# A change to a kernel

A Trainium2 kernel in Tile. Each change is traced through the code before it is run; then its result is given, and at the end why.

## The inputs

From the reference program:

~~~python
D_MODEL = 1024
BATCH = 1
SEQ = 256
DEPTH = 2
GRID_W = 64
CTX_LEN = 256
ROPE_BASE = 10000.0
N_MOD = 6
MLA_HEADS = 8
MLA_Q_RANK = 256
MLA_KV_RANK = 128
MLA_NOPE = 64
MLA_ROPE = 32
MLA_V = 64
MLA_SCALE = (MLA_NOPE + MLA_ROPE) ** -0.5
Q_BLOCK = 128
RET_HEADS = 8
RET_DK = 64
RET_DV = 64
RET_CHUNK = 128
DN_HEADS = 8
DN_DK = 128
DN_DV = 128
DN_CONV = 5
DN_CHUNK = 64
PEER_HEADS = 8
PEER_KEYS = 128
PEER_N = PEER_KEYS * PEER_KEYS
PEER_QDIM = 256
PEER_TOPK = 16
PEER_BLOCK = 128
DEEPNORM_ALPHA = (2 * DEPTH) ** 0.25
DEEPNORM_BETA = (8 * DEPTH) ** -0.25
N_EVEN = (DEPTH + 1) // 2
N_ODD = DEPTH // 2
AR_SIZES = (MLA_Q_RANK, MLA_KV_RANK, MLA_ROPE, RET_HEADS * RET_DK, RET_HEADS * RET_DK, RET_HEADS * RET_DV, RET_HEADS * RET_DV)
AR_IN = MLA_Q_RANK + MLA_KV_RANK + MLA_ROPE + 2 * RET_HEADS * RET_DK + 2 * RET_HEADS * RET_DV
AR_OUT = MLA_HEADS * MLA_V + RET_HEADS * RET_DV
DN_IN = 2 * DN_HEADS * DN_DK + 2 * DN_HEADS * DN_DV + 4 * DN_HEADS
~~~

The reference program's inputs, by name, type and shape:

~~~text
x: float32 [1, 256, 1024]
c: float32 [1, 1024]
ctx: float32 [1, 256, 1024]
c_ctx: float32 [1024]
ada_w: float32 [2, 1024, 6144]
ada_b: float32 [2, 6144]
ln1_g: float32 [2, 1024]
ln1_b: float32 [2, 1024]
ln2_g: float32 [2, 1024]
ln2_b: float32 [2, 1024]
ar_w_in: float32 [1, 1024, 2464]
mla_q_norm: float32 [1, 256]
mla_w_uq: float32 [1, 256, 768]
mla_kv_norm: float32 [1, 128]
mla_w_ukv: float32 [1, 128, 1024]
ret_gn_g: float32 [1, 512]
ar_w_out: float32 [1, 1024, 1024]
dn_w_in: float32 [1, 1024, 4128]
dn_conv: float32 [1, 5, 3072]
dn_a_log: float32 [1, 2, 8]
dn_dt_bias: float32 [1, 2, 8]
dn_norm_g: float32 [1, 128]
dn_w_out: float32 [1, 1024, 1024]
peer_w_q: float32 [2, 1024, 2048]
peer_k1: float32 [2, 8, 128, 128]
peer_k2: float32 [2, 8, 128, 128]
peer_u: float32 [2, 16384, 1024]
peer_v: float32 [2, 16384, 1024]
~~~

## The kernel

This version passes the check below. Parts that the changes do not touch are left out, as marked.

~~~python
# ... lines 1 to 6 stand in the diff
from concourse import mybir
F32 = mybir.dt.float32
F32R = mybir.dt.float32r
F16 = mybir.dt.float16
I32 = mybir.dt.int32
U32 = mybir.dt.uint32
AF = mybir.ActivationFunctionType
ALU = mybir.AluOpType
AX = mybir.AxisListType
PSUM = bass.MemoryType.PSUM
DRAM = bass.MemoryType.DRAM
P = 128
D = 1024
KD = D // P
T = 256
NTB = T // P
T2 = 2 * T
ALPHA = math.sqrt(2.0)
MLA_SCALE = 96.0 ** -0.5
NH = 8
NE = 128
TOPK = 16
OH = 16
WG = 32
# ... lines 31 to 36 stand in the diff
def _consts():
    c = {}
    c["ident"] = np.eye(P, dtype=np.float32)
    def rope(dim):
        n = dim // 4
        inv = 10000.0 ** (-np.arange(n, dtype=np.float64) / n)
        row = np.repeat(np.arange(T // 64), 64).astype(np.float64)
        col = np.tile(np.arange(64), T // 64).astype(np.float64)
        ang = np.concatenate([row[:, None] * inv, col[:, None] * inv], axis=-1)
        return np.cos(ang).T, np.sin(ang).T
    cos, sin = rope(32)
    cosf = np.concatenate([cos, cos])
    sinf = np.concatenate([-sin, sin])
    qt = np.zeros((P, 2 * T))
    qt[:64] = 1.0
    qt[64:96, :T] = 1.0
    qt[64:96, T:] = cosf
    qt[96:, T:] = sinf
    c["ropeq"] = qt.astype(np.float32)
    kt = np.zeros((P, 2 * T))
    kt[64:, :T] = 1.0
    kt[0:32, T:] = kt[32:64, T:] = sinf
    kt[64:96, T:] = kt[96:, T:] = cosf
    c["ropek"] = kt.astype(np.float32)
    cos, sin = rope(64)
    c["rcos"] = np.tile(np.concatenate([cos, cos]), (2, 1)).astype(np.float32)
    c["rsin"] = np.tile(np.concatenate([-sin, sin]), (2, 1)).astype(np.float32)
    perm = np.zeros((P, P), np.float32)
    for m in range(P):
        perm[(m // 64) * 64 + (m % 64 + 32) % 64, m] = 1.0
    c["perm"] = perm
    lg = np.log1p(-np.exp2(-5.0 - np.arange(NH)))[:, None, None]
    t = np.arange(T, dtype=np.float64)
    dself = np.exp(np.abs(t[None, :] - t[:, None])[None] * lg) * 0.125
    dctx = (np.exp((T + t[None, :] - t[:, None])[None] * lg) + np.exp((T - t[None, :] + t[:, None])[None] * lg)) * 0.125
    def lay(d):
        return np.ascontiguousarray(d.reshape(NH, NTB, P, T).transpose(0, 2, 1, 3)).astype(np.float32)
    c["dself"], c["dctx"] = lay(dself), lay(dctx)
    blk = np.zeros((P, P), np.float32)
    blk[:64, :64] = blk[64:, 64:] = 1.0 / 64
    c["blk"] = blk
    half = np.zeros((P, 2), np.float32)
    half[:64, 0] = half[64:, 1] = 1.0
    c["half"] = half
    i = np.arange(P)
    c["gt"] = (i[:, None] > i[None, :]).astype(np.float32)
    c["le"] = (i[:, None] <= i[None, :]).astype(np.float32)
    c["lt"] = (i[:, None] < i[None, :]).astype(np.float32)
    c["ge"] = (i[:, None] >= i[None, :]).astype(np.float32)
    q = i // 32
    c["own"] = (q[:, None] == np.arange(4)[None, :]).astype(np.float32)
    c["par"] = (q[:, None] % 2 == np.arange(2)[None, :]).astype(np.float32)
    c["nxt"] = np.stack([(q[:, None] + s == np.arange(4)[None, :]) & (q[:, None] % 2 == (1 - s) // 2) for s in (1, -1)], 1).astype(np.float32)
    return c
SMALL = {"ident": [P], "gt": [P], "le": [P], "lt": [P], "ge": [P], "own": [4], "par": [2], "nxt": [2, 4], "half": [2],
         "ada_c": [2, 6, KD], "ln_c": [2, 2, 2, KD], "q_norm": [2], "kv_norm": [1], "gn_g": [4],
         "dn_conv": [24, 5], "dn_al": [16], "dn_dt": [16], "dn_ng": [1]}
def _kmaj(w):
    k, n = w.shape
    return np.ascontiguousarray(w.reshape(k // P, P, n).transpose(1, 0, 2))
def _chunks(w):
    k, n = w.shape
    return np.ascontiguousarray(w.reshape(k // P, P, n // P, P).transpose(2, 1, 0, 3))
def _bcast(v):
    return np.ascontiguousarray(np.broadcast_to(v[None, :], (P, v.shape[0])))
def _cols(v):
    return np.ascontiguousarray(v.reshape(-1, P).T)
def layout(i):
    i = {k: np.asarray(v) for k, v in i.items()}
    a = {}
    x = np.concatenate([i["ctx"][0], i["x"][0]])
    a["x"] = np.ascontiguousarray(x.reshape(4, P, D).transpose(1, 0, 2))
    a["xT"] = _kmaj(np.ascontiguousarray(x.T))
    a["cc"] = np.ascontiguousarray(np.stack([_cols(i["c_ctx"]), _cols(i["c"][0])], -1))
    a["c_row"] = np.ascontiguousarray(np.broadcast_to(np.stack([i["c_ctx"], i["c"][0]]), (P, 2, D)))
    a["ada_w"] = np.ascontiguousarray(i["ada_w"][0, :, :2 * D].reshape(KD, P, 4, 512).transpose(2, 1, 0, 3))
    a["ada_t"] = np.ascontiguousarray(i["ada_w"].transpose(0, 2, 1).reshape(2, 6, KD, P, D))
    a["ada_c"] = np.ascontiguousarray(i["ada_b"].reshape(2, 6, KD, P).transpose(3, 0, 1, 2))
    for n in ("ln1_g", "ln1_b", "ln2_g", "ln2_b"):
        a[n] = np.stack([_bcast(i[n][l]) for l in range(2)])
    a["ln_c"] = np.ascontiguousarray(np.stack([np.stack([np.stack([_cols(i[f"ln{w}_{z}"][l]) for z in "gb"], 1) for w in (1, 2)], 1) for l in range(2)], 1))
    w = i["ar_w_in"][0]
    kr = w[:, 384:416]
    sw = np.concatenate([kr[:, 16:], kr[:, :16]], 1)
    wt = np.concatenate([w[:, :384], sw, sw, kr, kr, w[:, 416:1440], w[:, 1952:2464]], 1)
    a["ar_in"] = _chunks(wt)
    a["ar_rv"] = _kmaj(w[:, 1440:1952])
    uq = i["mla_w_uq"][0].reshape(256, NH, 96)
    r = uq[:, :, 64:]
    uq = np.concatenate([uq, r[:, :, 16:], r[:, :, :16]], -1)
    a["uq"] = _kmaj(uq.reshape(256, NH * P))
    ukv = i["mla_w_ukv"][0]
    a["uk"] = np.ascontiguousarray(ukv)
    a["uv"] = np.ascontiguousarray(ukv.reshape(P, NH, P)[:, :, 64:].reshape(P, 512))
    a["q_norm"] = _cols(i["mla_q_norm"][0])
    a["kv_norm"] = _cols(i["mla_kv_norm"][0])
    a["gn_g"] = _cols(i["ret_gn_g"][0])
    a["ar_out"] = _kmaj(i["ar_w_out"][0])
    w = i["dn_w_in"][0]
    a["dn_in"] = _chunks(w[:, :4096])
    a["dn_ab"] = _kmaj(w[:, 4096:])
    a["dn_conv"] = np.ascontiguousarray(i["dn_conv"][0].reshape(5, 24, P).transpose(2, 1, 0))
    a["dn_al"] = _bcast(i["dn_a_log"][0].reshape(16))
    a["dn_dt"] = _bcast(i["dn_dt_bias"][0].reshape(16))
    a["dn_ng"] = _cols(i["dn_norm_g"][0])
    a["dn_out"] = _kmaj(i["dn_w_out"][0])
    a["p_wq"] = np.stack([_chunks(i["peer_w_q"][l]) for l in range(2)])
    k12 = np.stack([i["peer_k1"], i["peer_k2"]], 2)
    a["p_k"] = np.ascontiguousarray(k12.transpose(0, 4, 1, 2, 3).reshape(2, P, 16, P))
    a["p_u"] = np.ascontiguousarray(i["peer_u"].reshape(2, NE, P, KD, P).transpose(0, 1, 4, 3, 2))
    a["p_v"] = np.ascontiguousarray(i["peer_v"].reshape(2, NE, P, D))
    a.update(_consts())
    a["small"] = np.concatenate([a.pop(n).reshape(P, -1) for n in SMALL], 1)
    return a
def weave(*gens, until=None, steps=1):
    live = list(gens)
    while live:
        for g in list(live):
            if next(g, live) is live:
# ... lines 156 to 170 stand in the diff
    def tile(self, shape, dtype, tag=None, **kw):
        pool, tag, bufs = self.other.get(tag, (self.pool, tag, kw.pop("bufs", None)))
        return pool.tile(shape, dtype, tag=tag, **{**kw, "bufs": bufs})
class Model:
    def __init__(self, nc, tc, a, dbg=None):
        self.nc, self.tc, self.a = nc, tc, a
        self.dbg = dbg or (lambda *x: None)
        self.n = 0
    def pool(self, es, name, bufs=1, space=None, side="left"):
        kw = {} if space is None else {"space": space}
        return es.enter_context(self.tc.tile_pool(name=name, bufs=bufs, side=side, reuse_waits="tile", **kw))
    def mm(self, out, l, r, start=True, stop=True):
        self.nc.tensor.matmul(out, l, r, start=start, stop=stop)
    def mm3(self, out, ls, rs, start, stop):
        m = self.mm
        m(out, ls[0], rs[0], start, False)
        m(out, ls[0], rs[1], False, False)
        m(out, ls[1], rs[0], False, stop)
    def split(self, pool, x, shape, tag, bufs=None, eng=None, hi_eng="act"):
        nc = self.nc
        self.n += 1
        hi = pool.tile(shape, F32R, tag=tag + "h", name=f"{tag}h{self.n}", bufs=bufs)
        lo = pool.tile(shape, F32R, tag=tag + "l", name=f"{tag}l{self.n}", bufs=bufs)
        if hi_eng == "act":
            nc.scalar.activation(hi, x, AF.Copy)
        else:
            nc.vector.tensor_copy(hi, x)
        (eng or nc.vector).tensor_sub(lo, x, hi.bitcast(F32))
        return hi, lo
    def consts(self, es):
        nc = self.nc
        p = self.const = self.pool(es, "const")
        small = p.tile([P, sum(int(np.prod(s)) for s in SMALL.values())], F32, name="small")
        nc.sync.dma_start(small, self.a["small"])
        self.c, at = {}, 0
        for n, s in SMALL.items():
            v = small[:, at:at + int(np.prod(s))]
            at += int(np.prod(s))
            if len(s) > 1:
                names = [f"d{i}" for i in range(len(s))]
                v = v.rearrange(f"p ({' '.join(names)}) -> p {' '.join(names)}", **dict(zip(names, s)))
            self.c[n] = v
        ones = p.tile([P, P], F32, name="c_ones")
        nc.vector.memset(ones, 1.0)
        self.c["ones"] = ones
        it = p.tile([P, P], F16, name="c_iota")
        nc.gpsimd.iota(it, pattern=[[1, P]], base=0, channel_multiplier=0, allow_small_or_imprecise_dtypes=True)
        self.c["iota"] = it
        for nm, v in (("e5", 1e-5), ("e6", 1e-6)):
            t = p.tile([P, 1], F32, name="c_" + nm)
            nc.vector.memset(t, v)
            self.c[nm] = t
        self.mod = {}
        for l in range(2):
            for m in range(6):
                self.mod[l, m] = p.tile([P, KD, 2], F32, name=f"mod{l}{m}")
    def ada_first(self, pool, ps, xT):
        nc = self.nc
        cc = pool.tile([P, KD, 2], F32, name="cc")
        nc.sync.dma_start(cc, self.a["cc"])
        nc.scalar.activation(cc, cc, AF.Silu)
        for m in range(2):
            rows = pool.tile([2, D], F32, tag="adar", name=f"adar{m}", bufs=1)
            for h in range(2):
                g = 2 * m + h
                o = ps.tile([P, 512], F32, tag="ps", name=f"adap{g}")
                for k0 in range(0, KD, 4):
                    w = pool.tile([P, 4, 512], F32, tag="adaw", name=f"adaw{g}{k0}", bufs=3)
                    nc.sync.dma_start(w, self.a["ada_w"][g, :, k0:k0 + 4, :])
                    for k in range(4):
                        self.mm(o[:2, :], cc[:, k0 + k, :], w[:, k, :], k0 + k == 0, k0 + k == KD - 1)
                nc.scalar.copy(rows[:, h * 512:(h + 1) * 512], o[:2, :])
                nc.scalar.dma_start(xT[:, 2 * g:2 * g + 2, :], self.a["xT"][:, 2 * g:2 * g + 2, :])
            o = ps.tile([P, KD, 2], F32, tag="ps", name=f"adat{m}")
            for k in range(KD):
                self.mm(o[:, k, :], rows[:, k * P:(k + 1) * P], self.c["ident"][:2, :2])
            b = self.c["ada_c"][:, 0, m, :].unsqueeze(2).broadcast_to([P, KD, 2])
            nc.vector.scalar_tensor_tensor(self.mod[0, m], o, float(m), b, ALU.add, ALU.add)
    def silu_rows(self, pool):
        t = pool.tile([P, 2, D], F32, name="c_row")
        self.nc.gpsimd.dma_start(t, self.a["c_row"])
        self.nc.scalar.activation(t, t, AF.Silu)
        self.crow = t
    def ada_unit(self, pool, l, m, k, streams):
        nc = self.nc
        self.n += 1
        w = pool.tile([P, D], F32, tag="adat", name=f"adat{l}{m}{k}", bufs=2)
        nc.sync.dma_start(w, self.a["ada_t"][l, m, k])
        for s in streams:
            j = pool.tile([P, D], F16, tag="adaj", name=f"adaj{l}{m}{k}{s}", bufs=1)
            acc = self.mod[l, m][:, k, s:s + 1]
            nc.vector.tensor_tensor_reduce(j, w, self.crow[:, s, :], op0=ALU.mult, op1=ALU.add, scale=1.0, scalar=self.c["ada_c"][:, l, m, k:k + 1], accum_out=acc)
            if m in (1, 4):
                nc.vector.tensor_scalar_add(acc, acc, 1.0)
    def gate_row(self, pool, ps, l, m, s):
        nc = self.nc
        t = pool.tile([P, D], F32, name=f"gate{l}{m}{s}")
        for h in range(2):
            o = ps.tile([P, 512], F32, tag="ps", name=f"adag{l}{m}{s}{h}")
            for k in range(4):
                self.row_bcast(pool, o[:, k * P:(k + 1) * P], self.mod[l, m][:, h * 4 + k, s:s + 1])
            nc.scalar.copy(t[:, h * 512:(h + 1) * 512], o)
        return t
    def row_bcast(self, pool, out, col):
        self.n += 1
        g = pool.tile([P, P], F32, tag="gcol", name=f"gcol{self.n}", bufs=3)
        self.nc.vector.tensor_scalar_mul(g, self.c["ones"], col)
        self.mm(out, g, self.c["ident"])
    def rstd(self, out, x, scale, eps):
        self.nc.scalar.activation(out, x, AF.Sqrt, bias=self.c[eps][:x.shape[0], :], scale=scale)
        self.nc.vector.reciprocal(out, out)
    def rstd_steps(self, pool, out, x, scale, eps, tag):
        nc, V = self.nc, self.nc.vector
        self.n += 1
        a, y, z = (pool.tile(out.shape, F32, tag=tag + n, name=f"{tag}{n}{self.n}", bufs=2) for n in "ayz")
# ... lines 286 to 293 stand in the diff
    def norm_rows(self, pool, l, which, tag=None):
        rows = []
        for z in "gb":
            t = pool.tile([P, D], F32, name=f"l{z}{l}{which}", **({"tag": tag, "bufs": 2} if tag else {}))
            self.nc.gpsimd.dma_start(t, self.a[f"ln{which}_{z}"][l])
            rows.append(t)
        return rows
    def gates(self, pool, ps, l, which, streams):
        return {s: self.gate_row(pool, ps, l, 2 if which == 1 else 5, s) for s in streams}
    def norm(self, pool, x, ys, gate, z=None):
        nc = self.nc
        self.n += 1
        n = self.n
        t = pool.tile([P, D], F32, tag="lnz", name=f"lnz{n}", bufs=2)
        st = pool.tile([P, 2, 6], F32, tag="lnst", name=f"lnst{n}", bufs=2)
        for h in range(2):
            sl = slice(h * 512, (h + 1) * 512)
            nc.vector.tensor_mul(t[:, sl], ys[h], gate[:, sl])
            if z is None:
                nc.vector.scalar_tensor_tensor(t[:, sl], x[:, sl], ALPHA, t[:, sl], ALU.mult, ALU.add)
            else:
                nc.vector.tensor_add(t[:, sl], t[:, sl], z[:, sl])
            nc.vector.bn_stats(st[:, h, :], t[:, sl])
        mv = pool.tile([P, 2], F32, tag="lnmv", name=f"lnmv{n}", bufs=2)
        nc.vector.bn_aggr(mv, st)
        rs = pool.tile([P, 2], F32, tag="lnrs", name=f"lnrs{n}", bufs=2)
        self.rstd(rs[:, :1], mv[:, 1:2], 1.0, "e5")
        nc.vector.scalar_tensor_tensor(rs[:, 1:], mv[:, 0:1], -1.0, rs[:, :1], ALU.mult, ALU.mult)
        nc.scalar.activation(x, t, AF.Identity, bias=rs[:, 1:], scale=rs[:, :1])
    def affine(self, eng, x, rows):
        eng.tensor_mul(x, x, rows[0])
        eng.tensor_add(x, x, rows[1])
    def modulate(self, pool, ps, l, m, x, s, hs, i0, ln):
        nc = self.nc
        sl = slice(i0 * P, (i0 + 2) * P)
        g, b = (self.c["ln_c"][:, ln[0], ln[1] - 1, z, :] for z in range(2))
        sc = pool.tile([P, KD], F32, tag="msc", name=f"msc{l}{m}{s}", bufs=2)
        sh = pool.tile([P, KD], F32, tag="msh", name=f"msh{l}{m}{s}", bufs=2)
        nc.vector.tensor_mul(sc, self.mod[l, m + 1][:, :, s], g)
        nc.vector.tensor_mul(sh, self.mod[l, m + 1][:, :, s], b)
        nc.vector.tensor_add(sh, sh, self.mod[l, m][:, :, s])
        for k in range(KD):
            self.n += 1
            o = ps.tile([P, 512], F32, tag="ps", name=f"xt{self.n}")
            for i in range(2):
                nc.tensor.transpose(o[:, i * P:(i + 1) * P], x[2 * s + i][:, k * P:(k + 1) * P], self.c["ident"])
            t = pool.tile([P, T], F32, tag="hf", name=f"hf{self.n}", bufs=3)
            nc.vector.tensor_scalar(t, o[:, :T], sc[:, k:k + 1], sh[:, k:k + 1], ALU.mult, ALU.add)
            nc.scalar.copy(hs[0][:, k, sl], t)
            (nc.gpsimd if k % 2 else nc.vector).tensor_sub(hs[1][:, k, sl], t, hs[0][:, k, sl].bitcast(F32))
    def norm_modulate(self, pool, ps, ln, mod, x, streams, ys, gates, hs, zs=None):
        l, m = mod
        def norms(s, y):
            for tb in (2 * s, 2 * s + 1):
                self.norm(pool, x[tb], y[tb], gates[s], zs and zs[tb])
        y = {2 * streams[0] + i: ys(2 * streams[0] + i) for i in range(2)}
        norms(streams[0], y)
        for i, s in enumerate(streams):
# ... lines 352 to 357 left out
    def mixer0(self, open_x, open_h):
        nc, a, c = self.nc, self.a, self.c
        es, eq, eh, ew, ep = (ExitStack() for _ in range(5))
# ... lines 361 to 494 left out
        with ExitStack() as e2:
# ... lines 496 to 502 left out
            weave(low(), pipe([key()] + [ret_proj(j) for j in range(4, 16)], 2), units())
            weave(ret_v())
# ... lines 505 to 625 left out
        rest = pipe([retain(hp) for hp in range(4)], 2)
        weave(pipe([attend(h) for h in range(NH)], 3), until=rest)
        ea.close()
        with ExitStack() as e2:
            p = self.pool(e2, "m0o", 1, side="right")
            w = []
            for k in range(KD):
# ... lines 633 to 635 left out
                next(rest, None)
            weave(rest)
# ... lines 638 to 651 left out
            rows = self.gates(p, ps, 0, 1, (0, 1))
# ... lines 653 to 660 left out
    def route(self, l, hs, parts, ps, first, pd, early):
# ... lines 662 to 666 left out
        V = p.tile([P, nb, NH, 2, TOPK], F32, name=f"V{l}")
        I = p.tile([P, nb, NH, 2, TOPK], U32, name=f"I{l}")
        SC = p.tile([P, nb, NH, TOPK], F32, name=f"SC{l}")
        J = p.tile([P, nb, NH, TOPK], U32, name=f"J{l}")
# ... lines 671 to 718 left out
        def choose(part):
            pr = pipe([project(part, j) for j in range(16)], 2)
            for _ in range(2 * AHEAD):
                next(pr)
                yield
            tp = chain.from_iterable(top(part, j) for j in range(16))
            while True:
# ... lines 726 to 731 left out
        gates, iT, gT = [None] * nb, [None] * nb, [None] * nb
        def decode(part):
            tbs = parts[part]
            n = len(tbs)
            M = n * NH * TOPK
            t0, u = slice(tbs[0], tbs[0] + n), f"{l}{part}"
            g = p.tile([P, n * NH, TOPK], F32, tag="g", bufs=min(2, len(parts)), name="g" + u)
            SCv = SC[:, t0].rearrange("p b h k -> p (b h) k")
            nc.vector.tensor_sub(g, SCv, SCv[:, :, 0:1].broadcast_to([P, n * NH, TOPK]))
            nc.scalar.activation(g, g, AF.Exp)
            gs = p.tile([P, n * NH], F32, tag="gs", bufs=min(2, len(parts)), name="gs" + u)
# ... lines 743 to 745 left out
            nc.vector.tensor_mul(g, g, gs.unsqueeze(2).broadcast_to([P, n * NH, TOPK]))
# ... lines 747 to 763 left out
            If = p.tile([P, n, NH, 2, TOPK], F16, tag="If", bufs=min(2, len(parts)), name="If" + u)
            nc.vector.tensor_copy(If, I[:, t0])
            for i, tb in enumerate(tbs):
                gates[tb] = g[:, i * NH:(i + 1) * NH, :], ra[:, i * P:(i + 1) * P], rb[:, i * P:(i + 1) * P], If[:, i]
        def slots(tb):
            t = f"{l}{tb}"
            g, ra, rb, If = gates[tb]
            tr = ps.tile([P, 512], F32, tag="ps", name="tr" + t)
            for n, r in enumerate((ra, rb)):
# ... lines 773 to 776 left out
                eh = eq.rearrange("p (h k) a -> p h k a", h=NH)
                nc.vector.tensor_tensor(eh, eh, If[:, :, n, :].unsqueeze(2).broadcast_to([P, NH, TOPK, 16]), ALU.mult)
# ... lines 779 to 821 left out
        for part, tbs in enumerate(parts):
            weave(work)
# ... lines 824 to 828 left out
            for _ in range(lead):
# ... lines 830 to 832 left out
            for i, tb in enumerate(tbs):
                if i + 1 < len(tbs):
                    slots(tbs[i + 1])
                weave(spread(tb, *SHARE[part + 1 == len(parts)]), until=work)
        weave(work)
        es.close()
        return wd
    class Dense:
# ... lines 841 to 844 left out
        def early(self, es, ps):
            self.pg = self.m.pool(es, f"gelu{self.l}", 1)
            return chain.from_iterable(self.act(c, ps, "ps") for c in range(self.ring))
# ... lines 848 to 860 left out
        def run(self, wd, done, pool, psa, psv, fill, sums=None, ready=None):
# ... lines 862 to 897 left out
            for c0 in [*range(0, NE - 2 * G, G), NE - 2 * G]:
                group = []
                for c in range(c0, c0 + G if c0 < NE - 2 * G else NE):
                    if c >= done:
                        weave(self.act(c, psa, "act", False))
# ... lines 903 to 918 left out
    def deltanet(self, hs, next_h, open_x, ahead, xt, ps):
# ... lines 920 to 926 left out
        vd = self.dram.tile([4, P, NH, P], F32, name="vd")
        p = self.pool(es, "dn", 1, side=side)
        kT = p.tile([P, NH, T2], F32, name="kT")
        sm = {n: p.tile([P, 4, 16], F32, name=n) for n in ("g", "beta", "negc", "sfx", "tot")}
        ew = ExitStack()
        pv = self.pool(ew, "dnv", 2)
# ... lines 933 to 938 left out
        def gates(pw, pv):
            w = pv.tile([P, KD, 32], F32, tag="wab", name="wab", bufs=1)
            nc.sync.dma_start(w, a["dn_ab"])
            ws = self.split(pv, w, [P, KD, 32], "ab", bufs=1)
            al, dt = c["dn_al"], c["dn_dt"]
            nc.scalar.activation(al, al, AF.Exp)
            nc.vector.tensor_scalar_mul(al, al, -1.0)
            xa, xb, y, t2 = (pw.tile([P, 4, 16], F32, name="sp" + n, bufs=1) for n in "abcd")
            o = ps.tile([P, 512], F32, tag="ps", name="abp")
            for k in range(KD):
                self.mm3(o[:32, :], (ws[0][:, k, :], ws[1][:, k, :]), (hs[0][:, k, :], hs[1][:, k, :]), k == 0, k == KD - 1)
            ab = pw.tile([32, 4, P], F32, name="abT", bufs=1)
            nc.scalar.copy(ab, o[:32, :].rearrange("p (b t) -> p b t", b=4))
            yield
            o = ps.tile([P, 4, 32], F32, tag="ps", name="abt")
            for tb in range(4):
                nc.tensor.transpose(o[:, tb, :], ab[:, tb, :], c["ident"][:32, :32])
            nc.vector.tensor_add(xa, o[:, :, :16], dt.unsqueeze(1).broadcast_to([P, 4, 16]))
            nc.scalar.activation(xb, o[:, :, 16:], AF.Exp, scale=-1.0)
            nc.vector.tensor_scalar_add(xb, xb, 1.0)
            nc.vector.reciprocal(sm["beta"], xb)
            nc.vector.tensor_scalar_mul(t2, xa, -1.0)
            nc.vector.tensor_tensor(y, xa, t2, ALU.min)
            nc.scalar.activation(y, y, AF.Exp)
            nc.vector.tensor_scalar_add(t2, y, 2.0)
            nc.vector.reciprocal(t2, t2)
            nc.vector.tensor_mul(y, y, t2)
            nc.vector.tensor_mul(t2, y, y)
            f = sm["g"]
            nc.vector.memset(f, 2.0 / 17)
            for n in range(15, 0, -2):
                nc.vector.tensor_mul(f, f, t2)
                nc.vector.tensor_scalar_add(f, f, 2.0 / n)
            nc.vector.tensor_mul(f, f, y)
            nc.vector.scalar_tensor_tensor(f, xa, 0.0, f, ALU.max, ALU.add)
            nc.vector.tensor_mul(f, f, al.unsqueeze(1).broadcast_to([P, 4, 16]))
            for _ in range(8):
                yield
            for n, (mf, mb) in (("negc", ("le", "ge")), ("sfx", ("gt", "lt")), ("tot", ("ones", "ones"))):
                o = ps.tile([P, 512], F32, tag="ps", name="ds" + n)
                ov = o[:, :64].rearrange("p (b u) -> p b u", b=4)
                for d, m in enumerate((mf, mb)):
                    self.mm(ov[:, :, d * 8:d * 8 + 8], c[m], sm["g"][:, :, d * 8:d * 8 + 8])
                nc.scalar.activation(sm[n], ov, AF.Exp)
            nc.vector.tensor_scalar_mul(sm["negc"], sm["negc"], -1.0)
        cw = c["dn_conv"]
        def heads(kind, h0, pool, bufs):
            n = f"{kind}{h0}"
            t0 = T if kind in (0, 3) else 0
            ns = 1 if kind in (0, 3) else 2
            N = T2 - t0
            nb = N // P
            if kind < 3:
                cv = pool.tile([P, 2, N], F32, tag="cv", name="cv" + n, bufs=bufs)
            for i in range(2):
                j = kind * 8 + h0 + i
                ws = weights(a["dn_in"][j], f"{j}")
                o = ps.tile([P, 512], F32, tag="ps", name=f"dz{j}")
                step = T if kind == 1 and h0 < 4 else N
                for s in range(0, N, step):
                    sl = slice(t0 + s, t0 + s + step)
                    for k in range(KD):
                        self.mm3(o[:, s:s + step], (ws[0][:, k, :], ws[1][:, k, :]), (hs[0][:, k, sl], hs[1][:, k, sl]), k == 0, k == KD - 1)
                if kind == 3:
                    t = pv.tile([P, N], F32, tag="gt", name=f"gt{j}", bufs=2)
                    nc.scalar.activation(t, o[:, :N], AF.Tanh, scale=0.5)
                    nc.vector.scalar_tensor_tensor(gT[:, h0 + i, :], t, 1.0, o[:, :N], ALU.add, ALU.mult)
                    yield
                    continue
                xp = pv.tile([P, 2, T + 4], F32, tag="xp", name=f"xp{j}")
                nc.vector.memset(xp[:, :, 0:2], 0.0)
                nc.vector.memset(xp[:, :, T + 2:], 0.0)
                nc.scalar.copy(xp[:, :ns, 2:T + 2], o[:, :N].rearrange("p (s t) -> p s t", s=ns))
                co = cv[:, i, :].rearrange("p (s t) -> p s t", s=ns)
                nc.scalar.activation(co, xp[:, :ns, 0:T], AF.Copy, scale=cw[:, j, 0:1])
                for q in range(1, 5):
                    nc.vector.scalar_tensor_tensor(co, xp[:, :ns, q:q + T], cw[:, j, q:q + 1], co, ALU.mult, ALU.add)
                if i == 0:
# ... lines 1017 to 1027 stand in the diff
                    for tb in range(4):
                        nc.tensor.transpose(o[:, tb, :], cv[:, i, tb * P:(tb + 1) * P], c["ident"])
                    nc.scalar.mul(st[:, i], o, 0.5)
                    nc.sync.dma_start(vd[:, :, h0 + i, :].rearrange("b p d -> p b d"), st[:, i])
# ... lines 1032 to 1037 stand in the diff
                    self.mm(o[:, i * nb + tb:i * nb + tb + 1], sq[:, i, tb * P:(tb + 1) * P], c["ones"][:, :1])
            r = pv.tile([P, 2, nb], F32, tag=f"r{nb}", name="dr" + n, bufs=3)
            self.rstd_steps(pv, r, o[:, :2 * nb].rearrange("p (i b) -> p i b", i=2), 1.0, 4e-6, f"r{nb}")
            yield
            for i in range(2):
                h = h0 + i
                o = ps.tile([P, 512], F32, tag="ps", name=f"qb{n}{i}")
                for tb in range(nb):
                    self.row_bcast(pv, o[:, tb * P:(tb + 1) * P], r[:, i, tb:tb + 1])
                if kind == 0:
                    nc.vector.scalar_tensor_tensor(qT[:, h, :], cv[:, i, :], P ** -0.5, o[:, :T], ALU.mult, ALU.mult)
                else:
                    nc.vector.tensor_mul(kT[:, h, :], cv[:, i, :], o)
        def decay(pool, tg, h0, d, n, tag, bufs):
            mr, ml = (("le", "gt"), ("ge", "lt"))[d]
            u = slice(d * 8 + h0, d * 8 + h0 + 4)
            rg = pool.tile([P, 4, P], F32, tag="rg", name="rg" + n, bufs=2)
            nc.gpsimd.tensor_tensor(rg, c[mr].unsqueeze(1).broadcast_to([P, 4, P]), sm["g"][:, tg, u].unsqueeze(2).broadcast_to([P, 4, P]), ALU.mult)
            o = ps.tile([P, 512], F32, tag="ps", name="gd" + n)
            self.mm(o, c[ml], rg.rearrange("p u i -> p (u i)"))
            E = pool.tile([P, 4, P], F32, tag=tag, name="E" + n, bufs=bufs)
            nc.scalar.activation(E, o.rearrange("p (u i) -> p u i", u=4), AF.Exp)
            nc.gpsimd.tensor_mul(E, E, c[mr].unsqueeze(1).broadcast_to([P, 4, P]))
            return E, rg
        class Inverse:
            pass
        def inv_rows(I, h0):
            I.sc1 = self.dram.tile([32, P, 32], F32, name=f"sc1{h0}")
            I.sc2 = self.dram.tile([32, P, 32], F32, name=f"sc2{h0}")
            for tg in range(4):
                tsl = slice(tg * P, (tg + 1) * P)
                es4 = [decay(pi, tg, h0, d, f"{tg}{h0}{d}", "E", 2)[0] for d in range(2)]
                yield
                kk = ps.tile([P, 4, P], F32, tag="ps", name=f"kk{tg}{h0}")
                for i in range(4):
                    self.mm(kk[:, i, :], kT[:, h0 + i, tsl], kT[:, h0 + i, tsl])
                for d in range(2):
                    for i in range(4):
                        ui = d * 8 + h0 + i
                        nc.vector.scalar_tensor_tensor(I.BT[:, tg, d * 4 + i, :], kk[:, i, :], sm["beta"][:, tg, ui:ui + 1], es4[d][:, i, :], ALU.mult, ALU.mult)
                dg = pi.tile([P, 8, 32], F32, tag="dg", name=f"dg{tg}{h0}", bufs=2)
                db = pi.tile([P, 4, 32], F32, tag="db", name=f"db{tg}{h0}", bufs=2)
                for b in range(4):
                    sl = slice(b * 32, b * 32 + 32)
                    nc.scalar.copy(dg[sl, :4], I.BT[sl, tg, :4, sl])
                    nc.scalar.copy(db[sl], I.BT[sl, tg, 4:, sl])
                nc.vector.transpose(dg[:, 4:].rearrange("p u c -> p (u c)"), db.rearrange("p u c -> p (u c)"))
                nc.sync.dma_start(I.sc1[tg * 8:(tg + 1) * 8].rearrange("u p c -> p u c"), dg)
                yield
        def inv_solve(I, h0):
            L = pi.tile([P, 32, 32], F32, tag="sv", name=f"L{h0}", bufs=5)
            nc.sync.dma_start(L.rearrange("p r c -> p (r c)"), I.sc1.rearrange("m (b r) c -> (m b) (r c)", b=4))
            Tt = pi.tile([P, 32, 32], F32, tag="sv", name=f"Tt{h0}", bufs=5)
            nc.gpsimd.memset(Tt, 0.0)
            nc.gpsimd.memset(Tt.rearrange("p r c -> p (r c)")[:, ::33], 1.0)
            tm = pi.tile([P, 32, 32], F32, tag="sv", name=f"tm{h0}", bufs=5)
            for b in range(31):
                n, m = b + 1, 31 - b
                tv = tm.rearrange("p r c -> p (r c)")[:, :n * m].rearrange("p (r c) -> p r c", r=n)
                nc.vector.tensor_tensor(tv, L[:, b:b + 1, b + 1:].broadcast_to([P, n, m]), Tt[:, :n, b:b + 1].broadcast_to([P, n, m]), ALU.mult)
                nc.vector.tensor_sub(Tt[:, :n, b + 1:], Tt[:, :n, b + 1:], tv)
                if b % 3 == 2:
                    yield
            nc.sync.dma_start(I.sc2.rearrange("m (b r) c -> (m b) (r c)", b=4), Tt.rearrange("p r c -> p (r c)"))
            r1 = I.r1 = pi.tile([P, 4, 8, 32], F32, tag="sv", name=f"r1{h0}", bufs=5)
            nc.sync.dma_start(r1.rearrange("p b u c -> p (b u) c"), I.sc2.rearrange("m p c -> p m c"))
            yield
            yield
            r2 = I.r2 = pi.tile([P, 4, 8, 32], F32, tag="sv", name=f"r2{h0}", bufs=5)
            nc.vector.transpose(r2.rearrange("p b u c -> p (b u c)"), r1.rearrange("p b u c -> p (b u c)"))
        def inv_join(I, h0, tg, d):
            TD, TX = ((I.r2, I.r1)[z][:, tg, d * 4:d * 4 + 4, :] for z in (d, 1 - d))
            BT = I.BT[:, tg, d * 4:d * 4 + 4, :]
            u0 = d * 8 + h0
            u = slice(u0, u0 + 4)
            n = f"{h0}{tg}{d}"
            def ji(b, w):
                j, i = slice(b, b + w), slice(b + w, b + 2 * w)
                return (i, j) if d else (j, i)
            def spread(out, x, mask):
                w = mask.shape[1]
                nc.vector.tensor_tensor(out.rearrange("p u (b c) -> p u b c", c=32), x, mask.unsqueeze(1).unsqueeze(3).broadcast_to([P, 4, w, 32]), ALU.mult)
            O = pj.tile([P, 4, P], F32, tag="O", name="O" + n, bufs=4)
            spread(O, BT.rearrange("p u (b c) -> p u b c", c=32), c["nxt"][:, d, :])
            spread(X[:, tg, u, :], TX.unsqueeze(2).broadcast_to([P, 4, 4, 32]), c["own"])
            TC = pj.tile([P, 4, 64], F32, tag="TC", name="TC" + n, bufs=6)
            spread(TC, TD.unsqueeze(2).broadcast_to([P, 4, 2, 32]), c["par"])
            yield
            Y = pj.tile([P, 4, 32], F32, tag="Y", name="Y" + n, bufs=3)
            o = ps.tile([P, 4, 32], F32, tag="ps", name="y" + n)
            for q in range(4):
                self.mm(o[:, q, :], O[:, q, :], TD[:, q, :])
            nc.scalar.copy(Y, o)
            yield
            o = ps.tile([P, 4, P], F32, tag="ps", name="x" + n)
            o2 = ps.tile([P, 4, 32], F32, tag="ps", name="t" + n)
            for q in range(4):
                self.mm(o2[:, q, :], X[:, tg, u0 + q, :], Y[:, q, :])
                self.mm(o[:32, q, :], Y[:, q, :], X[:, tg, u0 + q, :])
            for b in (0, 64):
                j, i = ji(b, 32)
                cc = slice(32, 64) if d else slice(0, 32)
                nc.vector.tensor_scalar_mul(TC[i, :, cc], o2[i, :, :], -1.0)
                nc.scalar.mul(X[j, tg, u, i], o[:32, :, i], -1.0)
            yield
            j, i = ji(0, 64)
            Y = pj.tile([P, 4, 64], F32, tag="Y2", name="Z" + n, bufs=3)
            o = ps.tile([P, 4, 64], F32, tag="ps", name="yy" + n)
            for q in range(4):
                self.mm(o[i, q, :], BT[j, q, i], TC[j, q, :])
            nc.scalar.copy(Y[i], o[i])
            yield
            o = ps.tile([P, 4, 64], F32, tag="ps", name="xx" + n)
            for q in range(4):
                self.mm(o[j, q, :], Y[i, q, :], X[i, tg, u0 + q, i])
            nc.scalar.mul(X[j, tg, u, i], o[j], -1.0)
        def joins(I, h0):
            return pipe([inv_join(I, h0, tg, d) for tg in range(4) for d in range(2)], 6)
# ... lines 1156 to 1167 stand in the diff
        ew.close()
        h = next_h()
        ex = ExitStack()
        pc = self.pool(ex, "dnc", 1)
        S = pc.tile([P, 16, P], F32, name="S")
        X = pc.tile([P, 4, 16, P], F32, name="X")
        def queries(tb, h0):
            tg = 2 + tb
            es4 = []
            for d in range(2):
                n = f"q{tb}{h0}{d}"
                u = slice(d * 8 + h0, d * 8 + h0 + 4)
                E, rg = decay(px, tg, h0, d, n, "E", 3)
                es4.append(E)
                o = ps.tile([P, 512], F32, tag="ps", name="gr" + n)
                self.mm(o, c["ones"], rg.rearrange("p u i -> p (u i)"))
                nc.scalar.activation(QD[:, tb, u, :], o.rearrange("p (u i) -> p u i", u=4), AF.Exp)
                nc.gpsimd.tensor_mul(QD[:, tb, u, :], QD[:, tb, u, :], qT[:, h0:h0 + 4, tb * P:(tb + 1) * P])
                yield
            qk = ps.tile([P, 4, P], F32, tag="ps", name=f"qk{tb}{h0}")
            for i in range(4):
                self.mm(qk[:, i, :], kT[:, h0 + i, tg * P:(tg + 1) * P], qT[:, h0 + i, tb * P:(tb + 1) * P])
            for d in range(2):
                u = slice(d * 8 + h0, d * 8 + h0 + 4)
                nc.vector.tensor_mul(AT[:, tb, u, :], qk, es4[d])
            yield
        def recur(s, d, h0):
            for step in range(NTB):
                tb = step if d == 0 else NTB - 1 - step
                tg = 2 * s + tb
                tsl = slice(tg * P, (tg + 1) * P)
                u0 = d * 8 + h0
                u = slice(u0, u0 + 4)
                n = f"{s}{step}{d}{h0}"
                zero = s == 0 and step == 0
                last = s == 1 and step == NTB - 1
                if not last:
                    o = ps.tile([P, 4, P], F32, tag="ps", name="kt" + n)
                    for q in range(4):
                        nc.tensor.transpose(o[:, q, :], kT[:, h0 + q, tsl], c["ident"])
                    kd = pc.tile([P, 4, P], F32, tag="kd", name="kd" + n, bufs=4)
                    nc.vector.tensor_mul(kd, o, sm["sfx"][:, tg, u].unsqueeze(2).broadcast_to([P, 4, P]))
                vt = pc.tile([P, 4, P], F32, tag="vt", name="vt" + n, bufs=4)
                nc.sync.dma_start(vt, vd[tg, :, h0:h0 + 4, :])
                if zero:
                    R = vt
                else:
                    o = ps.tile([P, 4, P], F32, tag="ps", name="ks" + n)
                    for q in range(4):
                        self.mm(o[:, q, :], kT[:, h0 + q, tsl], S[:, u0 + q, :])
                    R = pc.tile([P, 4, P], F32, tag="R", name="R" + n, bufs=3)
                    for q in range(4):
                        nc.vector.scalar_tensor_tensor(R[:, q, :], o[:, q, :], sm["negc"][:, tg, u0 + q:u0 + q + 1], vt[:, q, :], ALU.mult, ALU.add)
                    yield
                o = ps.tile([P, 4, P], F32, tag="ps", name="tr" + n)
                for q in range(4):
                    self.mm(o[:, q, :], X[:, tg, u0 + q, :], R[:, q, :])
                vn = pc.tile([P, 4, P], F32, tag="vn", name="vn" + n, bufs=4)
# ... lines 1226 to 1249 left out
        weave(inv_solve(IB, 4), until=ja, steps=2)
        weave(ja)
        weave(joins(IB, 4), *[recur(0, d, 0) for d in range(2)])
        ei.close()
        ex2 = ExitStack()
        oT = self.pool(ex2, "dnot", 1, side=side).tile([P, NH, T], F32, name="oT")
# ... lines 1256 to 1258 left out
        weave(*[recur(0, d, 4) for d in range(2)], pipe([queries(tb, h0) for h0 in (0, 4) for tb in range(NTB)], 2))
        weave(*[recur(1, d, h0) for h0 in (0, 4) for d in range(2)])
# ... lines 1261 to 1270 left out
        yh = po.tile([P, NH, T], F32R, name="yh", bufs=1)
        yl = po.tile([P, NH, T], F32R, name="yl", bufs=1)
        gate = self.gates(pn, ps, 1, 1, (1,))
# ... lines 1274 to 1303 left out
        weave(pipe([gated(h) for h in range(0, NH, 2)], 3))
# ... lines 1305 to 1309 left out
def build(nc, tc, a, out, dbg=None, upto="all"):
    es = ExitStack()
    with es:
# ... lines 1313 to 1356 left out
        def prepare():
            ea.close()
            kept.update(m.gates(m.pool(ed, "ln0", 1, side="right"), psm, 0, 2, (0, 1)))
# ... lines 1360 to 1384 left out
        with ed:
# ... lines 1386 to 1394 left out
            gates = m.gates(pn, psm, 1, 2, (1,))
# ... lines 1396 to 1400 left out
            for tb in range(2):
                m.norm(pn, x[2 + tb], last(tb), gates[1])
# ... lines 1403 to 1407 left out
def kernel(**inputs):
    import concourse.bacc as bacc
    from concourse.bass_utils import run_bass_kernel_spmd
    nc = bacc.Bacc("TRN2", target_bir_lowering=False, num_devices=1)
    arrays = layout(inputs)
    aps = {n: nc.dram_tensor(n, v.shape, mybir.dt.from_np(v.dtype), kind="ExternalInput").ap() for n, v in arrays.items()}
    out = nc.dram_tensor("out_0_dram", (T, D), F32, kind="ExternalOutput").ap()
# ... lines 1415 to 1418 left out
~~~

## The check

Each version is built for the chip and then run in the instruction-level simulator with its race detector on. The run must end, and the outputs must be finite and agree with the reference within bounds. A version can fail by a data race, a semaphore race, a deadlock, NaN or inf, wrong values, a read of memory that it has not written, or a refusal by the build. The simulator fills memory that was never written with NaN and refuses most reads of bytes that still belong to an earlier tile. Tile gives a tile its slot at its first write; tiles of one tag take their slots in the order in which the code first writes them, while other ready work may be reordered; a deadlock over slots is found when the kernel is built.

## Change 1, to the kernel above

~~~diff
--- before.py
+++ after.py
@@ -1,6 +1,6 @@
 import math
 from contextlib import ExitStack
-from itertools import chain
+from itertools import chain, count
 import numpy as np
 import concourse.bass as bass
 import concourse.tile as tile
@@ -31,6 +31,7 @@
 WC = 4
 EARLY = 14
 LEAD = 15
+KLEAD = 12
 SHARE = (4, 13), (5, 12)
 SB = 2
 AHEAD = 1
@@ -156,15 +157,21 @@
                 live.remove(g)
         for _ in range(steps if until is not None else 0):
             next(until, None)
-def pipe(gens, width):
+def pipe(gens, width, every=1):
     gens, live = list(gens), []
-    while gens or live:
-        if gens and len(live) < width:
+    for n in count():
+        if not gens and not live:
+            return
+        if gens and len(live) < width and n % every == 0:
             live.append(gens.pop(0))
         for g in live[::-1]:
             if next(g, live) is live:
                 live.remove(g)
             yield
+def after(n, gen):
+    for _ in range(n):
+        yield
+    yield from gen
 class Tags:
     def __init__(self, pool, **other):
         self.pool, self.other = pool, other
@@ -286,8 +293,8 @@
         V.tensor_scalar(a, x, scale, eps, ALU.mult, ALU.add)
         V.tensor_single_scalar(z.bitcast(U32), a.bitcast(U32), 1, ALU.logical_shift_right)
         V.tensor_scalar(y.bitcast(U32), z.bitcast(U32), -1.0, float(0x5F3759DF), ALU.mult, ALU.add)
-        for i in range(4):
-            o = out if i == 3 else y
+        for i in range(3):
+            o = out if i == 2 else y
             V.tensor_mul(z, y, y)
             V.scalar_tensor_tensor(z, z, -0.5, a, ALU.mult, ALU.mult)
             V.scalar_tensor_tensor(o, z, 1.5, y, ALU.add, ALU.mult)
@@ -1017,11 +1024,12 @@
                     yield
             if kind == 3:
                 return
+            yield
             t = pv.tile([P, 2, N], F32, tag="sq", name="dth" + n, bufs=2)
             nc.scalar.activation(t, cv, AF.Tanh, scale=0.5)
             nc.vector.scalar_tensor_tensor(cv, t, 1.0, cv, ALU.add, ALU.mult)
-            yield
             if kind == 2:
+                yield
                 st = pv.tile([P, 2, 4, P], F32, tag="sq", name="vst" + n, bufs=2)
                 for i in range(2):
                     o = ps.tile([P, 4, P], F32, tag="ps", name=f"dtr{n}{i}")
@@ -1032,6 +1040,7 @@
                 return
             sq = pv.tile([P, 2, N], F32, tag="sq", name="dsq" + n, bufs=2)
             nc.scalar.activation(sq, cv, AF.Square)
+            yield
             o = ps.tile([P, 512], F32, tag="ps", name="dss" + n)
             for i in range(2):
                 for tb in range(nb):
@@ -1156,12 +1165,12 @@
         IA, IB = Inverse(), Inverse()
         with ExitStack() as ek:
             pk = self.pool(ek, "dnk", 1, side=side)
-            weave(pipe([heads(1, h0, pk, 4) for h0 in range(0, NH, 2)], 4), gates(pk, pv))
+            rest = pipe([heads(kind, h0, pv, 3) for kind in (3, 2, 0) for h0 in range(0, NH, 2)], 3, 2)
+            weave(pipe([heads(1, h0, pk, 4) for h0 in range(0, NH, 2)], 4, 2), gates(pk, pv), until=after(KLEAD, rest))
         ei = ExitStack()
         pi = self.pool(ei, "dni", 1, side=side)
         for I, h0 in ((IA, 0), (IB, 4)):
             I.BT = pi.tile([P, 4, 8, P], F32, name=f"BT{h0}")
-        rest = pipe([heads(kind, h0, pv, 3) for kind in (3, 2, 0) for h0 in range(0, NH, 2)], 3)
         weave(inv_rows(IA, 0), until=rest, steps=1)
         weave(inv_solve(IA, 0), inv_rows(IB, 4), until=rest, steps=1)
         weave(rest)
~~~

### Trace

**1. The diff in order.**
- `count` is imported and `KLEAD = 12` added.
- `pipe` gains `every`: a new generator is admitted only when `n % every == 0`.
- `after(n, gen)` is new: n bare yields, then `yield from gen`.
- `rstd_steps` runs three Newton rounds instead of four, on tags `r{nb}a/y/z`.
- `heads`: the yield moves ahead of the tanh, kind 2 gets its own yield, and kinds 0 and 1 yield after the square. Tag `sq` (bufs 2) and one `ps` tile are touched.
- `rest` is created before the first weave, with `every=2`, and handed to it as `until=after(KLEAD, rest)`. It touches `pv` tags `cv`, `gt`, `xp`, `sq`, and also gT, vd and qT. Its old creation line after `dni` opens is removed.

**2. `pipe`.** With `every=1`, `n % 1 == 0` always holds, so older callers see the old sequence. With `every=2`, an iteration with `live` empty and n odd yields nothing, then n becomes even and a generator is admitted. The `return` comes once both lists are empty. It neither spins for ever nor skips a generator.

**3. Newton rounds.** The seed 0x5F3759DF has relative error of about 3.4e-2. Each round gives about 1.5e², so 1.7e-3, then 4.5e-6, then about 3e-11, below fp32 rounding. `o = out if i == 2 else y` with `range(3)` does write `out` in the last round. The values hold.

**4. Tag `sq`, two slots.** A kind 1 head now has steps s1 (i=0), s2 (i=1), s3 (dth, dsq), s4 (matmuls, rstd) and s5 (broadcast). With `every=2` the trips run:
- n=0: A s1. n=1: A s2.
- n=2: B s1, A s3. n=3: B s2, A s4.
- n=4: C s1, B s3, A s5.

Could B's dsq claim a slot whose reader is not yet emitted? A's reader, `self.mm(..., sq[:, i, ...], ...)`, sits in A s4 at n=3, before B s3 at n=4. The last head D follows the same offset. In the first weave `rest` would have to reach kind 2 or 0 to touch `sq`; step 6 counts how far it gets. No cycle shows.

**5. Space.** `dnk` coexists with `pv`'s kind 3 tags. `dnk` holds cv, 4 × 4096 B = 16 KiB, plus about 1.5 KiB for the gates tiles. `dni`, which later stands beside the same `pv`, holds two BT of 16 KiB and five `sv` of 4 KiB. That is 52 KiB before its other tags, so the later phase is the larger one. `gt` and `cv` of `pv` were already counted beside it. Where gT and qT are opened is left out, so that is not guessed at.

**6. How far does `rest` run in the first weave?** Each kind 1 head takes four yields and a terminating `next`, so five pipe steps; four heads make 20, and the weave round that sees exhaustion is the 21st. `gates` has 1 + 8 yields and ends earlier. Each round makes one `next(until, None)`, so the until side gets 21 calls. Calls 1 to 12 are consumed by `for _ in range(n): yield`. Call 13 enters `yield from gen`, so `rest` gets nine steps.

Kind 3 heads have two yields each, hence three steps:
- n=0: A1. n=1: A2.
- n=2: B1, A3. n=3: B2.
- n=4: C1, B3. n=5: C2.
- n=6: D1.

That is nine: A1, A2, B1, A3, B2, C1, B3, C2, D1. At the ninth, kind 3 head 6 has gone through i=0 only. No kind 2 or kind 0 head has been admitted, so `sq` was not touched from `rest`, which completes step 4.

**7. What happens to `rest` when that weave returns?** The only reference to the wrapper is the `until` argument. When `weave` returns, the `after` generator is suspended inside `yield from gen` and its last reference goes. Python finalises a suspended generator by closing it, and closing one that delegates through `yield from` first calls `close()` on the inner iterator. The inner iterator is the `rest` object itself. The name `rest` keeps the object alive but does not prevent its being closed. GeneratorExit is raised at the `yield` in `pipe`, nothing catches it, and `rest` is finished. Had the weave ended within 12 rounds, `gen` would have stayed untouched, but step 6 gives 21.

**8. Consequences.** `weave(inv_rows(IA, 0), until=rest, steps=1)` calls `next(until, None)`, which returns None each time with no error. `weave(rest)` gets the `live` sentinel at once and drops it. So these are never emitted:
- `gT[:, 7, :]`: the i=1 part of kind 3 head 6.
- All of kind 2, including its only printed write, `nc.sync.dma_start(vd[:, :, h0 + i, :]..., st[:, i])`.
- All of kind 0, including `scalar_tensor_tensor(qT[:, h, :], ...)`.

**9. First readers.** `recur(0, d, 0)` issues `nc.sync.dma_start(vt, vd[tg, :, h0:h0 + 4, :])`, and for the first step `R = vt` feeds `self.mm(o[:, q, :], X[...], R[:, q, :])`. `vd` is a `self.dram.tile` with no producer left. `queries` then reads `qT[:, h0:h0 + 4, ...]`, whose kind 0 writes are missing too. Inv work on kT, BT and X depends only on kind 1 heads and gates, which did finish, so nothing masks or precedes the fault. Tile gives a slot at first write, and `vd` may not even have one; in either form it is a read of memory nobody wrote.

**10. Remaining place.** In `heads`, tanh reads `cv` one yield later than before. `cv` of that head is held until its last reader, and at most three (`pv`) or four (`dnk`) heads are live against 3 and 4 bufs. That matches.

**11. Weighing.** The Newton cut, the pacing, the slots and the space all hold. The closed generator is certain on every schedule, because it is decided while the program is traced. The forecast is a read of never-written memory, met first at `vd` in `recur`. NaN further on, or a refusal at build over a tile without a write, are the lesser alternatives.

Verdict before the run: it reads memory that it has not written, or goes out of bounds (chance of passing: 4 in 100).

### Result

The version produced NaN or inf.

~~~text
NonfiniteError: vd_16175 has 65536 nan elements, 100%
~~~

## Trying a fix

Step 7 found this fault. The message's vd_16175, 65536 elements and 100% NaN, is the DRAM tile that the closed rest never fills. A repair can keep the delaying wrapper referenced until the drain; binding the wrapper itself to rest keeps KLEAD and the pacing.

~~~diff
--- before.py
+++ after.py
@@ -1166,6 +1166,6 @@
         with ExitStack() as ek:
             pk = self.pool(ek, "dnk", 1, side=side)
-            rest = pipe([heads(kind, h0, pv, 3) for kind in (3, 2, 0) for h0 in range(0, NH, 2)], 3, 2)
-            weave(pipe([heads(1, h0, pk, 4) for h0 in range(0, NH, 2)], 4, 2), gates(pk, pv), until=after(KLEAD, rest))
+            rest = after(KLEAD, pipe([heads(kind, h0, pv, 3) for kind in (3, 2, 0) for h0 in range(0, NH, 2)], 3, 2))
+            weave(pipe([heads(1, h0, pk, 4) for h0 in range(0, NH, 2)], 4, 2), gates(pk, pv), until=rest)
         ei = ExitStack()
         pi = self.pool(ei, "dni", 1, side=side)
~~~

The same suspended wrapper now serves all three later weaves, so gT, vd and qT are completed before ew closes. The twelve bare yields are spent once. The new risk is the cv tag of pv, 12 KiB in three slots, which the broken build never used, beside dnk; dni later needs more. On sq, each dsq is read one pipe step later, before the next head reaches its own. Left-out pools leave a small doubt. Chance of passing: 90 in 100.

The patched version passed the check.

The patched version passed, which confirms that keeping the wrapper referenced lets `rest` finish; it was not run on a chip. The patch cures the fault and gives up neither the delay nor the pacing. The Newton cut and moved yields were not tested alone. The try ties 65536 to the whole `vd` tile, which holds 4 × 128 × 8 × 128 = 524288 elements; the count fits one read, `vd[tg, :, h0:h0 + 4, :]`, 128 × 4 × 128.

## Why change 1 failed

By Python's generator semantics, closing a generator suspended in `yield from gen` closes `gen` too, even where another name still refers to it. Before the change, `rest` was created after the kind 1 weave and passed as a bare pipe under its own name, so no wrapper could be finalised. A chip would be harmed as well: the program lacks the DMAs and qT writes, so `vd` holds whatever DRAM held.

The trace in hindsight. The cause was reached. The forecast named a read of never-written memory and ranked NaN as a lesser alternative; the check reported it as NaN in `vd`. Steps 6 and 7 decided it, and their counts hold.

Step 5 is false in "about 1.5 KiB for the gates tiles": four tiles of 256 B plus `abT` at 2048 B make 3072 B. Its conclusion does not depend on that.

Step 9's "may not even have one" about slots was a guess. The message shows that the build went through and that the read of `vd` returned NaN. The Newton cut and `every=2` also stand in the patched version, which passed with them.

To carry over. When a change wraps a shared generator in a temporary one with `yield from` and passes it to a driver that stops early, check what still refers to the wrapper afterwards. Count whether the delegation has begun, because closing the wrapper then ends the inner generator and its later instructions silently disappear.
